# A change to a kernel

A Trainium2 kernel in Tile. Each change is traced through the code before it is run; then its result is given, and at the end why.

## The inputs

From the reference program:

~~~python
D_MODEL = 1024
BATCH = 1
SEQ = 256
DEPTH = 2
GRID_W = 64
CTX_LEN = 256
N_MIXERS = 4
MIX_RET, MIX_NAT, MIX_POOL, MIX_SWA = 0, 1, 2, 3
N_RET = len(range(MIX_RET, DEPTH, N_MIXERS))
N_NAT = len(range(MIX_NAT, DEPTH, N_MIXERS))
N_POOL = len(range(MIX_POOL, DEPTH, N_MIXERS))
N_SWA = len(range(MIX_SWA, DEPTH, N_MIXERS))
EPS = 1e-6
NEG_INF = -1e30
ROPE_BASE = 10000.0
FFN_HIDDEN = 2816
RET_HEADS = 4
RET_QK_DIM = D_MODEL // RET_HEADS
RET_V_DIM = 2 * RET_QK_DIM
RET_CHUNK = 128
NAT_HEADS = 16
NAT_HEAD_DIM = D_MODEL // NAT_HEADS
NAT_KH = 8
NAT_KW = 16
POOL_WINDOWS = (2, 4, 8, 16)
POOL_GROUPS = len(POOL_WINDOWS)
POOL_GROUP_DIM = D_MODEL // POOL_GROUPS
SWA_Q_HEADS = 16
SWA_KV_HEADS = 4
SWA_HEAD_DIM = D_MODEL // SWA_Q_HEADS
SWA_WINDOW = 128
SWA_BLOCK = 128
RMS_EPS = 1e-6
Q_BLOCK = 128
NEG_INF_2 = -1e30
T5_BUCKETS = 32
T5_MAX_EXACT = T5_BUCKETS // 2
T5_MAX_DISTANCE = 1024
DIFF_HEADS = 4
DIFF_HEAD_DIM = 64
MOBA_HEADS = 4
MOBA_HEAD_DIM = 128
def setup_inputs(seed=0):
    out = dict(first_inputs(seed))
    for name, value in second_inputs(seed + 1).items():
        if name != "x":
            out[name + "_2"] = value
    return out
def setup_inputs(seed=0):
    import zlib
    import numpy as np
    out = dict(_drawn_inputs(seed))
    spreads = {}
    factors = {'norm_g': 3.723,
     'ret_gn_g': 8.0,
     'nat_rpb': 8.0,
     'mla_q_norm_2': 5.756,
     'mla_kv_norm_2': 2.858}
    for name, (base, spread) in spreads.items():
        noise = np.random.default_rng([zlib.crc32(name.encode()), seed]).standard_normal(out[name].shape)
        drawn = base * np.exp(spread * noise) if base else spread * noise
        out[name] = jnp.asarray(drawn.astype(out[name].dtype))
    for name, factor in factors.items():
        out[name] = (out[name] * factor).astype(out[name].dtype)
    return out
~~~

## The kernel

This version passes the check below. Parts that the changes do not touch are left out, as marked.

~~~python
import math
from contextlib import ExitStack
from functools import partial
from types import SimpleNamespace
import numpy as np
import concourse.bass as bass
from concourse import mybir
F32 = mybir.dt.float32
F32R = mybir.dt.float32r
BF = mybir.dt.bfloat16
I32 = mybir.dt.int32
AF = mybir.ActivationFunctionType
OP = mybir.AluOpType
AX = mybir.AxisListType
D = 1024
NK = 8
FH = 22
# ... lines 18 to 30 left out
NOP = _Nop()
# ... lines 32 to 39 left out
class Pipe:
# ... lines 41 to 45 left out
    def add(self, stages):
# ... lines 47 to 58 left out
class Prog:
    def __init__(self, nc, tc, ctx, io, plan):
        self.io = io
        self.tc = tc
        self.rec = plan is None
        self.plan = [] if plan is None else plan
        if self.rec:
            self.nc = self.pinned = NOP
# ... lines 67 to 85 left out
        self.bg = []
# ... lines 87 to 89 left out
    def const(self, name, shape, dt=F32):
        if self.rec:
            return NOP
        return self.cpool.tile(shape, dt, name=name)
    def small(self, n, dt=F32):
        if self.rec:
            return NOP
        return self.sm.tile([128, n], dt, name=f"sm{n}")
    def psum(self):
        if self.rec:
            return NOP
        return self.pp.tile([128, 512], F32, name="ps")
    def slot(self, dt=F32):
        if self.rec:
            return NOP
        i = self.free_slots.pop(0)
        t = self.spool.tile([128, 512], dt, name=f"s{i}")
        self.where[id(t)] = (i, t)
        return t
    def rslot(self):
        return self.slot(F32R)
    def free(self, *ts):
        if self.rec:
            return
        for t in ts:
            i, _ = self.where.pop(id(t))
            self.free_slots.append(i)
    STAGE = 3
    SPLIT = 4
    def _dma_to(self, n):
        while self.ndma < min(n, len(self.plan)):
            ap, a, b, _ = self.plan[self.ndma]
            t = self.wst.tile([128, 1024], F32, name="wst")
# ... lines 123 to 126 left out
    def ensure(self, n):
        if self.rec:
            return
        n = min(self.nget + n, len(self.plan))
        while self.nsplit < n:
            i = self.nsplit
            if self.plan[i][3]:
# ... lines 134 to 136 left out
                self.ready[i] = self.staged.pop(i)
# ... lines 138 to 140 left out
            v = self.staged.pop(i)
            a, b = self.plan[i][1:3]
            h = self.wsp.tile([128, 1024], F32R, name="wh")
# ... lines 144 to 146 left out
            self.nc.scalar.activation(h, v, AF.Copy)
# ... lines 148 to 151 left out
    def get(self, ap, a, b, raw=False, ahead=2):
        if self.rec:
            self.plan.append((ap, a, b, raw))
            return (NOP, NOP)
        assert self.plan[self.nget][1:] == (a, b, raw), (self.nget, a, b)
        self.ensure(1 if raw else 1 + ahead)
        r = self.ready.pop(self.nget)
        self.nget += 1
        if self.bg and not raw and ahead:
            self.bg.pop(0)()
        return r
    def drain_bg(self):
        while self.bg:
            self.bg.pop(0)()
    def mm3(self, out, w, x, start, stop):
        mm = self.nc.tensor.matmul
        mm(out, w[0], x[0], start=start, stop=False)
        mm(out, w[0], x[1], start=False, stop=False)
        mm(out, w[1], x[0], start=False, stop=stop)
    def gemm(self, out, w, xs, k0=0, nk=None, first=True, last=True):
        nk = nk or len(xs)
        for i in range(nk):
            self.mm3(out, (w[0][:, i], w[1][:, i]), xs[k0 + i],
                     first and i == 0, last and i == nk - 1)
    def lead(self, src, halves, mm):
        for i, hv in enumerate(halves):
            src.stats(hv)
            src.bcast(hv)
            for k in range(NK):
                src.make(k, hv)
                if i + 1 < len(halves):
                    if k == 3:
                        src.stats(halves[i + 1])
                    if k == 5:
                        src.bcast(halves[i + 1])
                        src.make(0, halves[i + 1])
                mm(k, hv)
    def group(self, chunks, halves, src):
        accs = [self.psum() for _ in chunks]
        def mm(k, hv):
            _, a, b = hv
            hi, lo = src.x[k]
            for p, w in zip(accs, chunks):
                self.mm3(p[:, a:b], (w[0][:, k], w[1][:, k]), (hi[:, a:b], lo[:, a:b]), k == 0, k == NK - 1)
        self.lead(src, halves, mm)
        return src.x, accs
    def tail(self, halves, steps, src):
        for f in steps(halves[0]):
            f()
        s = steps(halves[1])
        for i, f in enumerate(s):
            f()
            if i == (0 if len(s) == 3 else 1):
                src.stats(halves[0])
            if i == (1 if len(s) == 3 else 2):
                src.bcast(halves[0])
                src.make(0, halves[0])
                src.make(1, halves[0])
    def split(self, hi, lo, src, scale=None):
        nc = self.nc
        if scale is None:
            nc.scalar.activation(hi, src, AF.Copy)
            nc.vector.tensor_sub(lo, src, hi.bitcast(F32))
        else:
            nc.scalar.activation(hi, src, AF.Copy, scale=scale)
            nc.vector.scalar_tensor_tensor(lo, src, scale, hi.bitcast(F32), op0=OP.mult, op1=OP.subtract)
    def st_add(self, src, a, b, last=False):
        nc = self.nc
        if self.acc is None:
            self.acc = self.slot()
            nc.scalar.activation(self.acc[:, a:b], src, AF.Square)
        else:
            sq = self.slot()
            nc.scalar.activation(sq[:, a:b], src, AF.Square)
            if last:
                self.acc_last = sq
            else:
                nc.vector.tensor_add(self.acc[:, a:b], self.acc[:, a:b], sq[:, a:b])
                self.free(sq)
    def pow_rstd(self, out, src, n, inv):
        self.nc.vector.tensor_scalar(out, src, inv, EPS, op0=OP.mult, op1=OP.add)
        self.nc.gpsimd.tensor_tensor(out, out, self.mhalf[:, :n], op=OP.pow)
    def st_rstd(self, a, b, last=True):
        nt = (b - a) // 128
        r = self.small(4)
        def sums(x):
            ps = self.psum()
            for t in range(nt):
                self.nc.tensor.matmul(ps[:, t:t + 1], x[:, a + t * 128:a + (t + 1) * 128], self.ones[:, :1],
                                      start=True, stop=True)
            return ps[:, :nt]
        if self.acc_last is None:
            self.pow_rstd(r[:, :nt], sums(self.acc), nt, 1.0 / D)
        else:
            e = self.small(4)
            self.nc.vector.tensor_scalar(e[:, :nt], sums(self.acc), 1.0 / D, EPS, op0=OP.mult, op1=OP.add)
            self.nc.vector.scalar_tensor_tensor(r[:, :nt], sums(self.acc_last), 1.0 / D, e[:, :nt],
                                                op0=OP.mult, op1=OP.add)
            self.nc.gpsimd.tensor_tensor(r[:, :nt], r[:, :nt], self.mhalf[:, :nt], op=OP.pow)
        if last:
            self.free(*[x for x in (self.acc, self.acc_last) if x is not None])
            self.acc = self.acc_last = None
        return r
    def bcast(self, r, nt):
        rb = self.psum()
        for t in range(nt):
            self.nc.tensor.matmul(rb[:, t * 128:(t + 1) * 128], r[:, t:t + 1].to_broadcast([128, 128]),
                                  self.ident, start=True, stop=True)
        return rb
    def ada(self, l, j, halves):
        prog, nc = self, self.nc
        T = halves[-1][2]
        class Src:
            def __init__(self):
                self.x = [None] * NK
                self.r, self.rb, self.done = {}, {}, set()
                self.tiles = []
            def stats(self, hv):
                v, a, b = hv
                if v not in self.r:
                    self.r[v] = prog.st_rstd(a, b, b == T)
            def bcast(self, hv):
                v, a, b = hv
                if v not in self.rb:
                    self.rb[v] = prog.bcast(self.r[v], (b - a) // 128)
            def make(self, k, hv):
                v, a, b = hv
                if (k, v) in self.done:
                    return
                self.done.add((k, v))
                if self.x[k] is None:
                    self.x[k] = prog.rslot(), prog.rslot()
                    self.tiles.extend(self.x[k])
                    self.x[k] = tuple(t[:, :T] for t in self.x[k])
                hi, lo = self.x[k]
                u = prog.slot()
                gs, sh = prog.mp(l, j, 1, k, v), prog.mp(l, j, 0, k, v)
                nc.vector.scalar_tensor_tensor(u[:, a:b], prog.h[k][:, a:b], gs, self.rb[v][:, :b - a],
                                               op0=OP.mult, op1=OP.mult)
                nc.scalar.activation(hi[:, a:b], u[:, a:b], AF.Identity, bias=sh)
                nc.vector.scalar_tensor_tensor(lo[:, a:b], u[:, a:b], sh, hi.bitcast(F32)[:, a:b],
                                               op0=OP.add, op1=OP.subtract)
                prog.free(u)
        return Src()
    def mp(self, l, j, kind, k, v):
        return self.P[l][:, 3 * j + kind, k, v:v + 1]
    def mod_tiles(self, l, group):
        j = group // 3
        nv = 2 if l == 0 or group in (0, 1, 2, 3, 4) else 1
        out = [(l, group, k, nv) for k in range(NK)]
        return out
    def queue_mod(self, groups, skip=0, params=True):
        if self.rec:
            return
        tiles = [x for l, g in groups for x in self.mod_tiles(l, g)][skip:]
        state = {"next": 0, "st": {}}
        def dma(n):
            while state["next"] < min(n, len(tiles)):
                l, g, k, nv = tiles[state["next"]]
                t = self.mst.tile([128, 1024], F32, name="mst")
                self.pinned.sync.dma_start(t, self.io["wm"][l, g * NK + k])
                state["st"][state["next"]] = t
                state["next"] += 1
        def one(i):
            def f():
                dma(i + 2)
                l, g, k, nv = tiles[i]
                t = state["st"].pop(i)
                for v in range(nv):
                    junk = self.junkp.tile([128, 1024], BF, name="junk")
                    self.pinned.vector.scalar_tensor_tensor(
                        junk, t, 1.0, self.sb[:, v], op0=OP.mult, op1=OP.mult,
                        accum_out=self.P[l][:, g, k, v:v + 1])
                if params and k == NK - 1:
                    self.mod_params(l, g, nv)
            return f
        self.bg += [one(i) for i in range(len(tiles))]
    def mod_params(self, l, g, nv):
        nc = self.nc
        p = self.P[l][:, g, :, :nv]
        nc.vector.tensor_add(p, p, self.bm[:, l, g, :].unsqueeze(2).to_broadcast([128, NK, nv]))
        j, kind = divmod(g, 3)
        if kind == 1:
            nc.vector.scalar_tensor_tensor(p, p, 1.0, self.ng[:, l, j, :].unsqueeze(2).to_broadcast([128, NK, nv]),
                                           op0=OP.add, op1=OP.mult)
        elif kind == 2 and j != 1:
            nc.vector.tensor_scalar(p, p, 0.5, None, op0=OP.mult)
    def ffn(self, l, f, j, halves, src, nxt, hook=None):
        nc, io = self.nc, self.io
        T = halves[-1][2]
        G = []
        def evac(a, b):
            s = self.slot()
            nc.scalar.activation(s[:, :T], a[:, :T], AF.Silu)
            nc.vector.tensor_mul(s[:, :T], s[:, :T], b[:, :T])
            if T == 512:
                hi, lo = self.rslot(), self.rslot()
                G.append((hi, lo))
                g = (hi, lo)
            else:
                t = self.rslot()
                G.append((t[:, :T], t[:, T:]))
                gt.append(t)
                g = G[-1]
# ... lines 356 to 366 stand in the diff
                p = self.psum()
                self.gemm(p[:, :T], w, xs)
                ab.append(p)
            evac(*ab)
            if T == 256 and m in hook:
                hook[m]()
        self.free(*src.tiles)
        parts = ((0, 8), (8, 8), (16, 6))
        for m in range(NK - 1 if T == 512 else NK):
            p = self.psum()
            for k0, n in parts:
                w = self.get(io["wout"][l, f, m, :, k0:k0 + n], n, 128)
                self.gemm(p[:, :T], w, G, k0, n, k0 == 0, k0 == 16)
            if m == NK - 1:
                self.ensure(3)
            self.residual(l, j, m, p, halves, True)
            if m == 1 and hook and T == 512:
                hook()
            if m >= 1 and T == 256:
                src = src2 = nxt() if m == 1 else src2
                for k in range(m + 1):
                    src.make(k)
        if T == 512:
            m = NK - 1
            ws = [self.get(io["wout"][l, f, m, :, k0:k0 + n], n, 128, ahead=0) for k0, n in parts]
            p = self.psum()
            def steps(hv):
                _, a, b = hv
                g = [(t[0][:, a:b], t[1][:, a:b]) for t in G]
                def step(w, k0, n):
                    def fn():
                        self.gemm(p[:, a:b], w, g, k0, n, k0 == 0, k0 == 16)
                        if k0 == 16:
                            self.residual(l, j, m, p, [hv], True)
# ... lines 401 to 403 left out
            self.tail(halves, steps, src)
# ... lines 405 to 410 left out
    def residual(self, l, j, m, p, halves, stats):
        for v, a, b in halves:
            self.nc.vector.scalar_tensor_tensor(self.h[m][:, a:b], p[:, a:b], self.mp(l, j, 2, m, v),
                                                self.h[m][:, a:b], op0=OP.mult, op1=OP.add)
        if stats:
            a, b = halves[0][1], halves[-1][2]
            self.st_add(self.h[m][:, a:b], a, b, m == NK - 1 and b - a == 256 and self.tail256)
    def ret_tables(self):
        nc, io = self.pinned, self.io
        d, z, s, t = (self.small(8) for _ in range(4)) if not self.rec else (NOP,) * 4
# ... lines 421 to 423 left out
        nc.gpsimd.dma_start(d, io["dec"].to_broadcast([128, 8]))
        nc.vector.memset(e, math.e)
        nc.vector.scalar_tensor_tensor(z, d, -1.0, d, op0=OP.mult, op1=OP.min)
        nc.gpsimd.tensor_tensor(z, e, z, op=OP.pow)
        nc.vector.tensor_scalar(s, z, 2.0, None, op0=OP.add)
# ... lines 429 to 432 left out
        for n in range(17, 0, -2):
            nc.vector.tensor_mul(t, t, z)
            nc.vector.tensor_scalar(t, t, 1.0 / n, None, op0=OP.add)
        nc.vector.tensor_mul(t, t, s)
        nc.vector.tensor_scalar(d, d, 0.0, None, op0=OP.min)
        nc.vector.scalar_tensor_tensor(lg, t, -2.0, d, op0=OP.mult, op1=OP.add)
        off, neg = self.const("lgoff", [128, 8]), self.const("lgneg", [128, 8])
        nc.vector.tensor_scalar(off, lg, 256.0, None, op0=OP.mult)
        nc.vector.tensor_scalar(neg, lg, -1.0, None, op0=OP.mult)
# ... lines 442 to 444 left out
        for h in range(4):
            f, b = slice(h, h + 1), slice(4 + h, 5 + h)
            row = []
            for jt in range(2):
                x = dif[:, jt * 256:jt * 256 + 256]
                tab, u = self.slot(), self.slot()
                nc.vector.tensor_scalar(u[:, :256], x, lg[:, f], None, op0=OP.mult)
                nc.vector.scalar_tensor_tensor(u[:, :256], x, neg[:, b], u[:, :256], op0=OP.mult, op1=OP.min)
# ... lines 453 to 457 left out
                row.append(tab)
            tabs.append(row)
        self.free(dif)
        self.tabs = tabs
    def ret(self, l, j, src, nxt):
        nc, io = self.nc, self.io
        HV = [(0, 0, 256), (1, 256, 512)]
# ... lines 465 to 470 left out
        H = [dict() for _ in range(4)]
        xs = None
        def rope(p1, p2, scale):
            out = []
            a, b, ta, tb = (self.slot() for _ in range(4))
            nc.scalar.activation(a, p1, AF.Copy, scale=scale)
            nc.scalar.activation(b, p2, AF.Copy, scale=scale)
# ... lines 478 to 483 left out
            for t in (a, b):
                hi, lo = self.rslot(), self.rslot()
# ... lines 486 to 489 left out
        def qk(h):
            nonlocal xs
            if xs is None:
                ch = [self.get(io["rqk"][i, h * 2 + n], NK, 128, ahead=0) for i in range(2) for n in range(2)]
                xs, ps = self.group(ch, HV, src)
            else:
                ps = []
                for i in range(2):
                    for n in range(2):
                        w = self.get(io["rqk"][i, h * 2 + n], NK, 128)
                        ps.append(self.psum())
                        self.gemm(ps[-1], w, xs)
# ... lines 502 to 506 left out
        def tokmajor(i, h):
            ps = [self.psum() for _ in range(4)]
            for c in range(4):
                w = self.get(io["rvg"][i, h, :, 2 * c:2 * c + 2], 2, 512)
                for n in range(2):
                    k = 2 * c + n
                    for t in range(4):
                        x = xs[k] if not self.rec else (NOP, NOP)
                        ts = slice(t * 128, t * 128 + 128)
                        self.mm3(ps[t], (x[0][:, ts], x[1][:, ts]), (w[0][:, n], w[1][:, n]), k == 0, k == NK - 1)
            return ps
        def v(h):
            H[h]["v"] = []
            for p in tokmajor(0, h):
                hi, lo = self.rslot(), self.rslot()
# ... lines 522 to 529 left out
        def scores(h):
            H[h]["a"] = []
            for jt in range(4):
# ... lines 533 to 535 left out
                for d in range(2):
                    kk, qq = H[h]["k"][d], H[h]["q"][d]
                    self.mm3(p[:, :n], (kk[0][:, js], kk[1][:, js]), (qq[0][:, :n], qq[1][:, :n]), d == 0, d == 1)
                tab = tabs[h][jt % 2] if not self.rec else NOP
                s, hi, lo = self.slot(), self.rslot(), self.rslot()
# ... lines 541 to 546 left out
        def o(h):
# ... lines 548 to 551 left out
            for it in range(4):
                p = self.psum()
                jts = range(4) if it < 2 else (2, 3)
                for n, jt in enumerate(jts):
                    A, V = H[h]["a"][jt], H[h]["v"][jt]
                    i = slice(it * 128, it * 128 + 128)
                    self.mm3(p, (A[0][:, i], A[1][:, i]), V, n == 0, n == len(jts) - 1)
# ... lines 559 to 563 left out
            for it in range(4):
                t = H[h]["g"][it] if not self.rec else NOP
                nc.vector.scalar_tensor_tensor(t, ps[it], mv[:, it, 0:1], t, op0=OP.subtract, op1=OP.mult)
                nc.scalar.activation(t, t, AF.Copy, scale=rs[:, it:it + 1])
# ... lines 568 to 570 left out
        def tr(h):
            H[h]["yT"] = []
            for d in range(4):
                p = self.psum()
                for it in range(4):
                    nc.tensor.transpose(p[:, it * 128:it * 128 + 128], H[h]["y"][it][:, d * 128:d * 128 + 128],
                                        self.ident)
                hi, lo = self.rslot(), self.rslot()
# ... lines 579 to 582 left out
        def out(h):
            def part(w, m, hv, stats):
                a, b = hv[0][1], hv[-1][2]
# ... lines 586 to 589 left out
                self.residual(l, j, m, p, hv, stats)
            for mp in range(4 if h < 3 else 2):
                w = self.get(io["rwo"][h, mp], 8, 128)
                for n in range(2):
                    part(w, 2 * mp + n, HV, h == 3)
            if h == 3:
                ws = [self.get(io["rwo"][h, mp], 8, 128, ahead=0) for mp in (2, 3)]
                self.ensure(2)
                nsrc.append(nxt())
                self.tail(HV, lambda hv: [partial(part, ws[m // 2 - 2], m, [hv], True) for m in range(4, NK)],
# ... lines 600 to 618 left out
    def nat(self, l, j, src, nxt):
        nc, io = self.nc, self.io
# ... lines 621 to 624 left out
        xs = src.x
        V = [[] for _ in range(4)]
        def vout(n, ps):
            for t in range(4):
                hi, lo = self.rslot(), self.rslot()
                self.split(hi, lo, ps[t])
                V[t].append((hi, lo))
        def vmm(ps, t, k, w, i):
            ts = slice(t * 128, t * 128 + 128)
            self.mm3(ps[t], (xs[k][0][:, ts], xs[k][1][:, ts]), (w[0][:, i], w[1][:, i]), k == 0, k == NK - 1)
        ps = [self.psum() for _ in range(4)]
        ws = [self.get(io["nv"][0, :, 2 * c:2 * c + 2], 2, 512, ahead=0) for c in range(4)]
        def mm(k, hv):
            for t in (0, 1) if hv[0] == 0 else (2, 3):
# ... lines 639 to 641 left out
        ps = [self.psum() for _ in range(4)]
        for c in range(4):
            w = self.get(io["nv"][1, :, 2 * c:2 * c + 2], 2, 512)
# ... lines 645 to 650 left out
        def proj_k(p):
            w = self.get(io["nqk"][1, p], NK, 128)
            a = self.psum()
            self.gemm(a, w, xs)
            hi, lo = self.rslot(), self.rslot()
# ... lines 656 to 766 left out
        nc, io = self.pinned, self.io
# ... lines 768 to 772 left out
        ps = self.psum()
# ... lines 774 to 862 left out
    def xplain(self, l, n, hsrc):
# ... lines 864 to 866 left out
        class Src:
            x = [None] * NK
            h = staticmethod(hsrc)
            def stats(self, hv):
                pass
            bcast = stats
            def make(self, k, hv):
                hsrc(k)
                g = prog.n2[:, l, n, k:k + 1]
                hi, lo = self.x[k] = prog.pair()
                h = prog.h[k][:, :256]
                nc.scalar.activation(hi, h, AF.Copy, scale=g)
                nc.vector.scalar_tensor_tensor(lo, h, g, hi.bitcast(F32), op0=OP.mult, op1=OP.subtract)
                prog.st_add(h, 0, 256)
# ... lines 881 to 885 left out
    def first_src(self):
        prog, nc = self, self.nc
        self.pairs = []
        class Src:
            x = [None] * NK
            acc = None
            def stats(self, hv):
                pass
            bcast = stats
            def make(self, k, hv=None):
                if self.x[k] is not None:
                    return
                g = prog.gp[:, k:k + 1]
                hi, lo = self.x[k] = prog.pair()
                h = prog.h[k][:, :256]
                nc.scalar.activation(hi, h, AF.Copy, scale=g)
                nc.vector.scalar_tensor_tensor(lo, h, g, hi.bitcast(F32), op0=OP.mult, op1=OP.subtract)
                q = prog.slot()
                nc.scalar.activation(q[:, :256], h, AF.Square, scale=prog.fg[:, k:k + 1])
                if self.acc is None:
                    self.acc = q
                else:
                    nc.vector.tensor_add(self.acc[:, :256], self.acc[:, :256], q[:, :256])
                    prog.free(q)
# ... lines 910 to 923 left out
            def settle(self):
                rb = prog.bcast(self.r1, 2)
# ... lines 926 to 929 left out
    def rms_rows(self, r):
        rb = self.bcast(r, 2)
# ... lines 932 to 934 left out
    def post(self, l, n, Y):
        nc = self.nc
        r = self.st_rstd(0, 256)
        rb = self.bcast(r, 2)
# ... lines 939 to 945 left out
    def block2(self, l, src):
        nc, io = self.nc, self.io
        ch = [self.get(io["w2"][l, m], NK, 128, ahead=0) for m in range(4)]
        xs, acc = self.group(ch, [(0, 0, 256)], src)
        xtiles, self.pairs = self.pairs, []
        r = src.rstd()
        rb = None
# ... lines 953 to 1036 left out
        def mla_q(c):
# ... lines 1038 to 1040 left out
            for h4 in range(4):
# ... lines 1042 to 1046 left out
                t = self.rslot()
# ... lines 1048 to 1050 left out
        def mla_k():
            w = self.get(io["ukn"][l], 8, 128)
            x, e = QK["ckv"], QK["kpe"]
            for h in range(8):
                p = self.psum()
                self.mm3(p[:, :256], (w[0][:, h], w[1][:, h]), (x[:, :256], x[:, 256:]), True, False)
                nc.tensor.matmul(p[:, :256], self.mx, e[:, :256], start=False, stop=False)
                nc.tensor.matmul(p[:, :256], self.mx, e[:, 256:], start=False, stop=True)
                t = self.rslot()
                self.split(t[:, :256], t[:, 256:], p[:, :256])
                QK[f"mk{h}"] = t
        def mla_v():
            w = self.get(io["ukv"][l], 1, 512)
            x = QK["ckv"]
            QK["mv"] = []
            for t in range(2):
# ... lines 1067 to 1069 left out
                self.mm3(p, (x[:, ts], x[:, tl]), (w[0][:, 0], w[1][:, 0]), True, True)
                hi, lo = self.rslot(), self.rslot()
# ... lines 1072 to 1075 left out
        def softmax(ps, bias, sc, es):
            s, sm = self.slot(), self.small(8)
            for o, n, a, b in ((0, 128, 0, 128), (128, 256, 256, 0)):
                nc.vector.scalar_tensor_tensor(s[:, o:o + n], ps[:, a:a + n], sc, bias[:, b:b + n],
                                               op0=OP.mult, op1=OP.add)
            for i, (o, n) in enumerate(((0, 128), (128, 256))):
                nc.vector.tensor_reduce(sm[:, i:i + 1], s[:, o:o + n], axis=AX.X, op=OP.max, negate=True)
            if es != 1.0:
                nc.vector.tensor_scalar(sm[:, 0:2], sm[:, 0:2], es, None, op0=OP.mult)
            for i, (o, n) in enumerate(((0, 128), (128, 256))):
# ... lines 1086 to 1089 left out
        def transposed(s):
            p = self.psum()
            tr = nc.tensor.transpose
            tr(p[:, 0:128], s[:, 0:128], self.ident)
            tr(p[:, 128:256], s[:, 128:256], self.ident)
            tr(p[:, 384:512], s[:, 256:384], self.ident)
            hi, lo = self.rslot(), self.rslot()
# ... lines 1097 to 1101 left out
        def scores(q, k):
            p = self.psum()
            for qt in range(2):
                a = qt * 128
                self.mm3(p[:, qt * 256:qt * 256 + 256], (q[:, a:a + 128], q[:, 256 + a:384 + a]),
                         (k[:, :256], k[:, 256:]), True, True)
            return p
        def pv(out, v, c, t):
            for kt in range(2):
                vv = v[kt] if not self.rec else (NOP, NOP)
                q = slice(256 * kt, 256 * kt + 256)
                self.mm3(out, (vv[0][:, c], vv[1][:, c]), (t[0][:, q], t[1][:, q]), kt == 0, kt == 1)
        def diff(h):
            u = {}
            def S():
# ... lines 1117 to 1122 left out
                if self.rec:
                    q = []
                nc.vector.tensor_scalar(m2[:, 6:8], m2[:, 4:6], self.neglam[:, l:l + 1], None, op0=OP.mult)
                for i, (a, b) in enumerate(((0, 128), (128, 384))):
                    nc.vector.tensor_scalar(s1[:, a:b], s1[:, a:b], m1[:, 4 + i:5 + i], None, op0=OP.mult)
                    nc.vector.scalar_tensor_tensor(s1[:, a:b], s2[:, a:b], m2[:, 6 + i:7 + i], s1[:, a:b],
                                                   op0=OP.mult, op1=OP.add)
# ... lines 1130 to 1134 left out
            def V():
# ... lines 1136 to 1139 left out
                nc.scalar.activation(o[:, :256], p[:, :256], AF.Copy)
# ... lines 1141 to 1150 left out
            def B():
                p = self.bcast(u["r"], 2)
                o = u["o"]
                nc.vector.scalar_tensor_tensor(o[:, :256], o[:, :256], self.sv[:, l, 0:1], p[:, :256],
                                               op0=OP.mult, op1=OP.mult)
                t = self.rslot()
# ... lines 1157 to 1160 left out
        def norm_p(s, sm):
            for i, (a, b) in enumerate(((0, 128), (128, 384))):
                nc.vector.tensor_scalar(s[:, a:b], s[:, a:b], sm[:, 4 + i:5 + i], None, op0=OP.mult)
        def moba(h):
# ... lines 1165 to 1175 left out
            def V():
# ... lines 1177 to 1179 left out
                t = self.rslot()
# ... lines 1181 to 1184 left out
        def mla(h):
# ... lines 1186 to 1196 left out
            def V():
# ... lines 1198 to 1202 left out
                if i:
                    t = self.rslot()
# ... lines 1205 to 1210 left out
        def gate(i):
# ... lines 1212 to 1215 left out
            o = s[:, 256 * (i % 2):256 * (i % 2) + 256] if not self.rec else NOP
            nc.vector.tensor_mul(o, p[:, :256], rb[:, :256])
# ... lines 1218 to 1223 left out
        rb = self.rms_rows(r)
# ... lines 1225 to 1245 left out
        self.free(*xtiles, rb)
# ... lines 1247 to 1251 left out
        for mp in range(4):
            ps = []
            for b in range(3):
                w = self.get(io["wbr"][l, b, mp], 8, 128)
# ... lines 1256 to 1260 left out
            for b in range(3):
                g = GT[b * 4 + mp] if not self.rec else NOP
                nc.vector.scalar_tensor_tensor(g, g, 1.0, ps[b], op0=OP.add, op1=OP.mult)
            g = [GT[b * 4 + mp] if not self.rec else NOP for b in range(3)]
            nc.vector.tensor_add(g[0], g[0], g[1])
            nc.vector.tensor_add(g[0], g[0], g[2])
            hi, lo = self.rslot(), self.rslot()
            nc.scalar.activation(hi, g[0], AF.Copy, scale=0.5)
            nc.vector.scalar_tensor_tensor(lo, g[0], 0.5, hi.bitcast(F32), op0=OP.mult, op1=OP.subtract)
# ... lines 1270 to 1276 left out
    def outs(self, W, parts, X):
        nc = self.nc
        Y = []
        for m in range(NK):
            p = self.psum()
            for i, (k0, n) in enumerate(parts):
                w = self.get(W[m, :, k0:k0 + n], n, 128)
# ... lines 1284 to 1289 left out
            nc.scalar.activation(y, p[:, :256], AF.Copy)
            self.st_add(p[:, :256], 0, 256, m == NK - 1)
        return Y
    def mlp2(self, l, src):
        nc, io = self.nc, self.io
        ch = [self.get(io["wup"][l, m], NK, 128, ahead=0) for m in range(4)]
        xs, acc = self.group(ch, [(0, 0, 256)], src)
# ... lines 1297 to 1299 left out
        def evac(p):
            v, t = self.slot(), self.rslot()
            nc.vector.scalar_tensor_tensor(v[:, :256], p[:, :256], 0.0, rb[:, :256], op0=OP.max, op1=OP.mult)
            nc.scalar.activation(t[:, :256], v[:, :256], AF.Square)
            nc.gpsimd.tensor_mul(v[:, 256:], v[:, :256], v[:, :256])
            nc.vector.tensor_sub(t[:, 256:], v[:, 256:], t.bitcast(F32)[:, :256])
            self.free(v)
            ut.append(t)
            U.append((t[:, :256], t[:, 256:]))
        for m in range(4, 32):
            w = self.get(io["wup"][l, m], NK, 128)
            p = self.psum()
            self.gemm(p[:, :256], w, xs)
            if m == 4:
                rb = self.rms_rows(r)
                for a in acc:
                    evac(a)
            evac(p)
        self.free(*xt, rb)
        Y = self.outs(io["wdn"][l], [(k, 8) for k in (0, 8, 16, 24)], U)
        self.free(*ut)
        return self.xplain(l + 1, 0, self.post(l, 3, Y))
    def start(self):
        nc, io = self.nc, self.io
        c = self.const
        cr = [self.slot() for _ in range(4)]
        for i in range(4):
            nc.sync.dma_start(cr[i][:1, :], io["cb"][:, i // 2, 512 * (i % 2):512 * (i % 2) + 512])
        sp = c("sp", [128, NK, 2])
        nc.sync.dma_start(sp, io["cp"])
        self.ident = c("ident", [128, 128])
        self.ones = c("ones", [128, 2])
        self.mhalf = c("mhalf", [128, 8])
# ... lines 1333 to 1340 stand in the diff
            for i in range(2):
                ps = self.psum()
                nc.tensor.matmul(ps, self.ones[:1, :1].to_broadcast([1, 128]), cr[2 * v + i][:1, :],
                                 start=True, stop=True)
# ... lines 1345 to 1382 stand in the diff
        L = [(0, 0, 256)]
        self.start()
        self.queue_mod([(0, g) for g in (2, 3, 4, 5, 6, 7, 8)])
        ada = lambda l, j, hv: (lambda: self.ada(l, j, hv))
        src = ada(0, 0, LC)()
        src = self.ffn(0, 0, 0, LC, src, ada(0, 1, LC), self.ret_tables)
        if stop == "ffn0":
            return self.dump()
        self.drain_bg()
        self.queue_mod([(1, g) for g in (0, 1, 2, 3, 4, 5, 6, 7, 8)])
        src = self.ret(0, 1, src, ada(0, 2, LC))
        if stop == "ret":
            return self.dump()
        src = self.ffn(0, 1, 2, LC, src, ada(1, 0, LC))
        if stop == "ffn1":
            return self.dump()
        src = self.ffn(1, 0, 0, LC, src, ada(1, 1, LC))
        if stop == "ffn2":
            return self.dump()
        self.drain_bg()
        self.tail256 = True
        src = self.nat(1, 1, src, ada(1, 2, L))
        if stop == "nat":
            return self.dump()
        src = self.ffn(1, 1, 2, L, src, self.first_src, {4: self.prep2, 16: self.prep2_bias})
        if stop == "ffn3":
            return self.dump()
        nl = 1 if stop == "s0" else 2
        for l in range(nl):
            src = self.mlp2(l, self.block2(l, src))
        for k in range(NK):
            src.h(k)
            nc.sync.dma_start(io["out"][:, k], self.h[k][:, :256])
    def dump(self):
        self.drain_bg()
        if not self.rec:
            for k in range(NK):
                self.nc.sync.dma_start(self.io["out"][:, k], self.h[k])
def layout(inputs):
    f = lambda a: np.ascontiguousarray(a)
    g = {k: np.asarray(v) for k, v in inputs.items()}
    o = {}
    h = np.concatenate([g["x"][0], g["ctx"][0]], 0)
    o["hx"] = f(h.T.reshape(NK, 128, 512).transpose(1, 0, 2))
    c2 = np.stack([g["c"][0], g["c_ctx"]])
    o["cb"] = f(c2[None])
    o["cp"] = f(c2.reshape(2, NK, 128).transpose(2, 1, 0))
    o["anti"] = np.ascontiguousarray(np.eye(128, dtype=np.float32)[::-1])
    o["ident"] = np.eye(128, dtype=np.float32)
# ... lines 1432 to 1438 stand in the diff
    o["win"] = tiles(g["ffn_w_in"], NK)
    o["wout"] = tiles(g["ffn_w_out"], FH)
    w = tiles(g["ret_w_in"][0][:, :2048], NK)
    o["rqk"] = w.reshape(2, 8, 128, NK, 128)
    w = g["ret_w_in"][0][:, 2048:].reshape(NK, 128, 2, 4, 512)
    o["rvg"] = f(w.transpose(2, 3, 1, 0, 4))
    w = g["ret_w_out"][0].reshape(4, 4, 128, 4, 2, 128)
    o["rwo"] = f(w.transpose(0, 3, 2, 4, 1, 5).reshape(4, 4, 128, 8, 128))
    o["gn"] = f(g["ret_gn_g"][0].reshape(16, 128).T)
    o["dec"] = f(np.concatenate([g["ret_decay_f"][0], g["ret_decay_b"][0]])[None])
    i = np.arange(256, dtype=np.float32)
    o["dif"] = f((i[None, :] - i[:, None]).reshape(2, 128, 256).transpose(1, 0, 2))
    inv = np.float32(10000.0) ** (-np.arange(0, 256, 2, dtype=np.float32) / np.float32(256))
    ang = (inv[:, None] * i[None, :]).astype(np.float32).astype(np.float64)
    o["rope"] = f(np.stack([np.cos(ang), np.sin(ang)], 1).astype(np.float32))
    w = g["nat_w_qkv"][0]
    o["nqk"] = tiles(w[:, :2048], NK).reshape(2, 8, 128, NK, 128)
    o["nv"] = f(w[:, 2048:].reshape(NK, 128, 2, 512).transpose(2, 1, 0, 3))
    o["nwo"] = tiles(g["nat_w_o"][0], NK)
    c0 = np.clip(np.arange(64) - 8, 0, 48)
    cc = np.arange(64)
    inw = (cc[None] >= c0[:, None]) & (cc[None] < c0[:, None] + 16)
    m = np.where(inw, 0.0, NEG).astype(np.float32)
    rel = np.clip(cc[None] - cc[:, None] + 15, 0, 30)
    rows = (5 - np.arange(2))[:, None] + np.arange(6)[None]
    b = g["nat_rpb"][0][:, rows[:, None, :, None], rel[None, :, None, :]]
    b = np.where(inw[None, None, :, None, :], b, np.float32(0))
    o["rpb"] = f(b.reshape(16, 128, 384))
    o["natmask"] = f(np.concatenate([m, m], 0))
# ... lines 1468 to 1470 left out
    big = 16 + (np.log(np.maximum(n, 1).astype(np.float32) / np.float32(16)) / np.float32(math.log(64.0))
                * np.float32(16)).astype(np.int32)
    b = np.where(n < 16, n, np.minimum(big, 31))
    o["hot"] = f((np.arange(32)[:, None] == b[None]).astype(np.float32))
    o["relmask"] = np.where(d < 0, NEG, 0.0).astype(np.float32)[None]
    q, k = np.arange(128)[:, None], np.arange(256)[None]
    o["tri"] = f(np.where(k > 128 + q, NEG, 0.0).astype(np.float32))
    o["pos"] = f(g["positions_2"]).astype(np.int32, copy=False).reshape(1, 256)
    iv = (10000.0 ** (-np.arange(16, dtype=np.float32) * np.float32(2.0) / np.float32(32))).astype(np.float32)
    rc = np.zeros((128, 4), np.float32)
# ... lines 1481 to 1486 left out
    o["lam"] = f(g["diff_lambda_2"].reshape(1, 512))
    cv = lambda a: a.reshape(2, NK, 128).transpose(2, 0, 1)
    o["n2"] = f(np.stack([cv(g[n + "_2"]) for n in
                          ("norm_mix_pre", "norm_mix_post", "norm_mlp_pre", "norm_mlp_post")], 2))
    o["fg"] = f(g["final_norm_g"].reshape(NK, 128).T)
    o["sv"] = f(np.concatenate([g["diff_subln_2"][None], g["mla_q_norm_2"].reshape(2, 2, 128).transpose(1, 0, 2),
                                g["mla_kv_norm_2"][None]], 0).transpose(2, 1, 0))
    m = np.arange(128)
    o["mx"] = f(((m[:, None] >= 64) & (m[None] >= 64) & (m[:, None] % 32 == m[None] % 32)).astype(np.float32))
    w = g["w_in_2"]
    kpe = w[:, :, 3456:3488]
    z = np.zeros((2, 1024, 64), np.float32)
    kt = np.concatenate([z, kpe, kpe[..., 16:], kpe[..., :16]], -1)
    fm = np.concatenate([w[..., 3072:3456], kt, w[..., 0:1024], w[..., 1536:2560], w[..., 3488:]], -1)
    o["w2"] = tiles(fm, NK)
    v = np.stack([w[..., 1024:1536], w[..., 2560:3072]], 1)
    o["w2v"] = f(v.reshape(2, 2, NK, 128, 512).transpose(0, 1, 3, 2, 4))
    uq = g["mla_w_uq_2"].reshape(2, 256, 8, 96)
    uq = np.concatenate([uq, uq[..., 80:96], uq[..., 64:80]], -1)
    o["uq"] = f(uq.reshape(2, 2, 128, 8, 128).transpose(0, 2, 3, 1, 4).reshape(2, 128, 16, 128))
    kv = g["mla_w_ukv_2"].reshape(2, 128, 8, 128)
    o["ukn"] = f(np.concatenate([kv[..., :64], np.zeros_like(kv[..., 64:])], -1))
    o["ukv"] = f(kv[..., 64:].reshape(2, 128, 1, 512))
    w = g["w_branch_2"].reshape(2, 3, 4, 128, 4, 2, 128)
    o["wbr"] = f(w.transpose(0, 1, 4, 3, 5, 2, 6).reshape(2, 3, 4, 128, 8, 128))
# ... lines 1512 to 1515 left out
def build(nc, tc, ctx, io, stop=None):
# ... lines 1517 to 1520 left out
def kernel(**inputs):
# ... lines 1522 to 1525 left out
    arrays, io = {}, {}
    for name, a in layout(inputs).items():
        arrays["in_" + name] = a
        io[name] = nc.dram_tensor("in_" + name, a.shape, mybir.dt.from_np(a.dtype), kind="ExternalInput").ap()
# ... lines 1530 to 1534 left out
    return np.ascontiguousarray(got.transpose(2, 1, 0).reshape(1, 256, 1024))
~~~

## The check

Each version is built for the chip and then run in the instruction-level simulator with its race detector on. The run must end, and the outputs must be finite and agree with the reference within bounds. A version can fail by a data race, a semaphore race, a deadlock, NaN or inf, wrong values, a read of memory that it has not written, or a refusal by the build. The simulator fills memory that was never written with NaN and refuses most reads of bytes that still belong to an earlier tile. Tile gives a tile its slot at its first write; tiles of one tag take their slots in the order in which the code first writes them, while other ready work may be reordered; a deadlock over slots is found when the kernel is built.

## Change 1, to the kernel above

~~~diff
--- before.py
+++ after.py
@@ -356,11 +356,14 @@
             self.split(g[0], g[1], s[:, :T])
             self.free(s)
         gt = []
-        ch = [self.get(io["win"][l, f, m + 22 * ab], NK, 128, ahead=0) for m in range(2) for ab in range(2)]
-        xs, accs = self.group(ch, halves, src)
-        evac(*accs[:2])
-        evac(*accs[2:])
-        for m in range(2, FH):
+        if (l, f) == (0, 0):
+            xs, accs = self.first_group(halves, src)
+        else:
+            ch = [self.get(io["win"][l, f, m + 22 * ab], NK, 128, ahead=0) for m in range(2) for ab in range(2)]
+            xs, accs = self.group(ch, halves, src)
+        for i in range(0, len(accs), 2):
+            evac(*accs[i:i + 2])
+        for m in range(len(accs) // 2, FH):
             ab = []
             for h in range(2):
                 w = self.get(io["win"][l, f, m + 22 * h], NK, 128)
@@ -1333,8 +1336,6 @@
         nc.vector.memset(self.ones, 1.0)
         nc.vector.memset(self.mhalf, -0.5)
         self.h = [self.slot() for _ in range(NK)]
-        for k in range(NK):
-            nc.sync.dma_start(self.h[k], io["hx"][:, k])
         nc.scalar.activation(sp, sp, AF.Silu)
         self.sb = c("sb", [128, 2, 1024])
         for v in range(2):
@@ -1345,38 +1346,66 @@
                 nc.scalar.activation(self.sb[:, v, 512 * i:512 * i + 512], ps, AF.Silu)
         self.free(*cr)
         self.P = [c(f"P{l}", [128, 9, NK, 2]) for l in range(2)]
-        self.queue_mod([(0, 1)], 4, False)
-        row = [self.slot() for _ in range(3)]
-        pt = self.psum()
-        for n in range(3):
-            ps = self.psum()
-            for q in range(4):
-                w = self.get(io["wms"][n, :, 2 * q:2 * q + 2], 2, 512, raw=True)
-                for i in range(2):
-                    k = 2 * q + i
-                    nc.tensor.matmul(ps[:2, :], sp[:, k], w[:, i], start=k == 0, stop=k == NK - 1) \
-                        if not self.rec else None
-                if (4 * n + q) % 3 == 1 and self.bg:
-                    self.bg.pop(0)()
-                if n == 0 and q == 1:
-                    nc.gpsimd.dma_start(self.ident, io["ident"])
-                    self.ng = c("ng", [128, 2, 3, NK])
-                    nc.gpsimd.dma_start(self.ng, io["ng"])
-                    self.bm = c("bm", [128, 2, 9, NK])
-                    nc.gpsimd.dma_start(self.bm, io["bm"])
-                if n == 1 and q == 0:
-                    for k in range(NK):
-                        self.st_add(self.h[k], 0, 512)
-            nc.scalar.activation(row[n][:2, :], ps[:2, :], AF.Copy)
-            for k in range(4):
-                o = 8 * n + 2 * k
-                nc.tensor.matmul(pt[:, o:o + 2], row[n][:2, k * 128:(k + 1) * 128], self.ident[:2, :2],
-                                 start=True, stop=True)
-        nc.vector.tensor_copy(self.P[0][:, 0].rearrange("p a b -> p (a b)"), pt[:, :16])
-        nc.vector.tensor_copy(self.P[0][:, 1, :4].rearrange("p a b -> p (a b)"), pt[:, 16:24])
-        self.mod_params(0, 0, 2)
-        self.mod_params(0, 1, 2)
-        self.free(*row)
+        s4, sel = self.rslot(), self.slot()
+        s4v = s4[:, :32].rearrange("p (k v) -> p k v", v=4)
+        nc.scalar.activation(s4v[:, :, :2], sp, AF.Copy)
+        nc.vector.tensor_sub(s4v[:, :, 2:], sp, s4v[:, :, :2].bitcast(F32))
+        ps = self.psum()
+        self.mod_block(0, sp, None, ps)
+        nc.gpsimd.dma_start(self.ident, io["ident"])
+        nc.gpsimd.dma_start(sel[:4, :2], io["sel"])
+        self.ng = c("ng", [128, 2, 3, NK])
+        nc.gpsimd.dma_start(self.ng, io["ng"])
+        self.bm = c("bm", [128, 2, 9, NK])
+        nc.gpsimd.dma_start(self.bm, io["bm"])
+        for k in range(NK):
+            nc.sync.dma_start(self.h[k], io["hx"][:, k])
+        for k in range(NK):
+            self.st_add(self.h[k], 0, 512)
+        self.mod_rows(0, 2, self.ident, ps)
+        self.s4, self.s4v, self.sel = s4, s4v, sel
+    def mod_block(self, n, s, s4, ps):
+        nc, io = self.nc, self.io
+        for q in range(4):
+            w = self.get(io["wms"][n, :, 2 * q:2 * q + 2], 2, 512, raw=s4 is None, ahead=0)
+            for i in range(2):
+                k = 2 * q + i
+                if s4 is None:
+                    nc.tensor.matmul(ps[:2, :], s[:, k], w[:, i] if not self.rec else NOP, start=k == 0, stop=k == NK - 1)
+                else:
+                    nc.tensor.matmul(ps[:4, :], s4[:, k], w[0][:, i], start=k == 0, stop=False)
+                    nc.tensor.matmul(ps[:4, :], s4[:, k], w[1][:, i], start=False, stop=k == NK - 1)
+    def mod_rows(self, n, nr, sel, ps):
+        nc = self.nc
+        row = self.slot()
+        nc.scalar.activation(row[:nr, :], ps[:nr, :], AF.Copy)
+        pt = ps
+        for i in range(4):
+            nc.tensor.matmul(pt[:, 2 * i:2 * i + 2], row[:nr, i * 128:(i + 1) * 128], sel[:nr, :2],
+                             start=True, stop=True)
+        p = self.P[0][:, :2, 2 * n:2 * n + 2, :]
+        pt = pt[:, :8].rearrange("p (a b c) -> p a b c", a=2, b=2)
+        nc.vector.tensor_add(p, pt, self.bm[:, 0, :2, 2 * n:2 * n + 2].unsqueeze(3).to_broadcast([128, 2, 2, 2]))
+        p = p[:, 1]
+        nc.vector.scalar_tensor_tensor(p, p, 1.0, self.ng[:, 0, 0, 2 * n:2 * n + 2].unsqueeze(2).to_broadcast([128, 2, 2]),
+                                       op0=OP.add, op1=OP.mult)
+        self.free(row)
+    def first_group(self, halves, src):
+        rb = self.bcast(self.st_rstd(0, 512), 4)
+        src.rb = {v: rb[:, a:b] for v, a, b in halves}
+        pm = self.psum()
+        accs = [self.psum() for _ in range(6)]
+        for k in range(NK):
+            for hv in halves:
+                src.make(k, hv)
+            w = self.get(self.io["wfirst"][k], 6, 128, ahead=0)
+            for i, p in enumerate(accs):
+                self.mm3(p, (w[0][:, i], w[1][:, i]), src.x[k], k == 0, k == NK - 1)
+            if k % 2 == 0 and k < NK - 2:
+                self.mod_block(k // 2 + 1, None, self.s4v, pm)
+                self.mod_rows(k // 2 + 1, 4, self.sel, pm)
+        self.free(self.s4, self.sel)
+        return src.x, accs
     def run(self, stop=None):
         nc, io = self.nc, self.io
         LC = [(0, 0, 256), (1, 256, 512)]
@@ -1432,7 +1461,11 @@
     o["ng"] = f(g["norm_g"].reshape(2, 3, NK, 128).transpose(3, 0, 1, 2))
     o["bm"] = f(g["b_mod"].reshape(2, 9, NK, 128).transpose(3, 0, 1, 2))
     wm = g["w_mod"]
-    o["wms"] = f(wm[0][:, :1536].reshape(NK, 128, 3, 512).transpose(2, 1, 0, 3))
+    w = wm[0][:, :2048].reshape(NK, 128, 2, 4, 256)
+    o["wms"] = f(w.transpose(3, 1, 0, 2, 4).reshape(4, 128, NK, 512))
+    w = g["ffn_w_in"][0, 0].reshape(NK, 128, 2, 22, 128)[:, :, :, :3]
+    o["wfirst"] = f(w.transpose(0, 1, 3, 2, 4).reshape(NK, 128, 6, 128))
+    o["sel"] = np.concatenate([np.eye(2, dtype=np.float32)] * 2)
     o["wm"] = f(wm.transpose(0, 2, 1).reshape(2, 72, 128, 1024))
     col = lambda w, nk: w.reshape(w.shape[:-2] + (nk, 128, w.shape[-1] // 128, 128))
     tiles = lambda w, nk: f(np.moveaxis(col(w, nk), (-4, -3, -2, -1), (-2, -3, -4, -1)))
~~~

### Trace

1. Hunks in order.
 - `ffn`: for (0,0) calls `first_group`; the evac loop runs over `len(accs)`, and m starts at `len(accs) // 2`.
 - `start`, first part: the eight `hx` loads leave their place.
 - `start`, second part: the raw three-row loop, its bg queue and `row` slots go. New are `s4` (F32R slot), `sel` (slot), one PSUM tile, block 0, the constants, then the `hx` loads and `st_add`.
 - New methods: `mod_block`, `mod_rows`, `first_group` (PSUM tag `ps`; pools `wst`, `wsp`, slots).
 - `layout`: `wms` becomes [4,128,8,512]; `wfirst` [8,128,6,128] and `sel` [4,2] are new.

2. Layout of `wms`. `reshape(NK, 128, 2, 4, 256)` makes column = kind*1024 + n*256 + c, and `transpose(3, 1, 0, 2, 4)` gives [n,p,k,kind,c]. Row columns 0..255 are therefore kind 0 and 256..511 kind 1, for feature chunks 2n and 2n+1.
 In `mod_rows`, i=0,1 are kind 0 and i=2,3 kind 1. `pt[:, 2*i:2*i+2]` puts (kind, chunk, v) at 4a+2b+c, which is what `"p (a b c) -> p a b c"` reads. The target `P[0][:, :2, 2n:2n+2, :]` is [128,2,2,2]. The bias view [128,2,2] with `unsqueeze(3)` broadcasts to it. Kind 1 then takes (p+1)*ng, as `mod_params` does for group 1; kind 0 takes only the bias. The values match.

3. Layout of `wfirst`. Index = m*2 + ab after `transpose(0, 1, 3, 2, 4)`, with m in 0..2. `evac(*accs[i:i + 2])` receives (a,b) of m=0,1,2, and the loop resumes at m=3. `get(..., 6, 128)` is a size already used by the (16,6) parts of `wout`.

4. Arithmetic of the split. Do four rows sum properly? `s4v[:, k]` is [128,4]: hi v0, hi v1, lo v0, lo v1. The matmuls with w[0] and w[1] accumulate all four products. `sel` is two stacked eye(2), so column v gets row v plus row v+2. Start is set only at k==0 on the w[0] matmul, stop at k==7 on the w[1] one. `row` and `sel` are both F32, K=4 at partition 0. In `start` nr is 2, with `ident[:2,:2]`. The sum is right.

5. Operands. `s4v[:, :, :2]` is written by ACT in F32R, and the lo columns by VectorE from `sp` and the F32 bitcast, both [128,8,2]. All 32 columns are written before `s4v[:, k]` is read. Both matmul operands are F32R in blocks 1..3 and F32 in block 0 (`raw=s4 is None`). `tensor_add(p, pt, ...)` has one PSUM input, the other in SBUF, within the limit the Trainium skill gives for VectorE. `gpsimd` takes DMAs and the existing pow on SBUF. A four-column F32R stationary operand is new; the Trainium skill does not say it is barred, and the M=4 output stays in quadrant 0.

6. Who writes P before `make` reads it? Block 0 in `start` fills chunks 0 and 1. In `first_group`, k=0 runs block 1 (chunks 2,3), k=2 block 2 (4,5), k=4 block 3 (6,7); k=6 is stopped by `k < NK - 2`. `make(2)` follows block 1 in code, `make(6)` block 3. Every read has an earlier writer, and Tile orders these through P's access history.
 `self.ident`, `ng`, `bm` and `sel` are loaded before `mod_rows(0, ...)` in code order, and `h[k]` before `st_add`.

7. PSUM slots. First writes in `first_group`: the sums tile of `st_rstd`, `rb`, six accumulators at k=0, then `pm` in block 1. The sums tile's only reader is `pow_rstd`'s `tensor_scalar`, which precedes `rb`, so it is released independently of the later ones. The tiles of `start` are also finished. Live together: rb + 6 + pm = 8, exactly the eight banks. Does anything else ask for a bank in the loop? `make` takes slots only; `mod_rows` sets `pt = ps`; `get` with ahead=0 fails `if self.bg and not raw and ahead`, so no background work runs, and that work uses no PSUM anyway. The pool's `bufs` stands in lines left out; fewer than eight would stop the build. No other PSUM pool shows in the printed lines. After the loop `rb` has its last read in `make(7)`, `pm` in block 3's add, and the accs in `evac`, so m=3 gets banks.

8. Reuse of one bank for row and transpose. ACT copies `ps[:nr, :]` to `row`; the four small matmuls read `row`, so they come after that copy and overwrite columns 0..7. Each has start=True, and the Trainium skill's PSUM page says this clears bits over the bank and not data, so the earlier column pairs survive for the add. The next block's first matmul with start=True overwrites `ps[:4, :]` after the add's read, an overlap Tile tracks. Its k=0 w[1] matmul finds the bits set and adds. No other group shares the bank: `pm` and each acc have their own. Blocks between mm3 groups therefore clear no bits of the accumulators.

9. Sums and broadcast. `st_rstd(0, 512)`: nt=4, `r` from `small(4)`, `mhalf` is [128,8]. `last=True` frees `acc`; `acc_last` is untouched because `st_add` passes no `last`. `bcast(r, 4)` fills 512 columns. `src.rb` holds views [0:256] and [256:512], and `make` takes `[:, :b - a]` of each, correctly relative. `src.x[k]` is set by the first half with T=512 and both halves are made before `mm3`.

10. Plan consistency. The recording pass runs the same calls: 4 raw (2,512), then (6,128), four (2,512), and so on. The raw tuple case is handled by `w[:, i] if not self.rec else NOP`. Slices of NOP and the rearrange on it occur in old code as well (`P[0]...rearrange`). The assert compares (a,b,raw), equal in both passes. Only one converted chunk is held at a time, where four were held before, so `wh` is under less strain.

11. Slots. In the loop: 8 h, 16 x, s4, sel, u, row, about 28. Later the same `ffn` holds 8 + 16 + 44, so the free list is long enough. `s4` and `sel` are freed after their last matmul. Each slot's next user writes after readers that stand earlier in code, so no cycle forms.

12. Background work. The old queue (0,1) had four items and four pops; both are gone, and P's group 1 is now fully written by `mod_rows`. The (0,2..8) queue has 56 items. `ffn` now gives 2*19 + 21 = 59 pops with ahead=2. Group 2 is ready long before `residual`, and groups 3 and 4 before `nxt`. `drain_bg` follows.

13. Weighing. No fault was found. The riskiest access is `pm`, the eighth bank, written as block and as transpose between the accumulations; it closes on `pt = ps` and the release of the sums tile, given eight buffers. The remaining doubts are the unseen pool depth and the narrow F32R stationary operand. The forecast is a pass.

Verdict before the run: it passes the check (chance of passing: 85 in 100).

### Result

The version passed the check.

## Why change 1 passed

A near version deadlocked:

~~~text
DeadlockException: Deadlock detected!
Tile ps_251 (needed by I-258, InstMatmult from kernel.py::1376) is waiting for a slot of tag 'ps' (without tag= or offset=, a tile's tag is its name) of pool 'psum' (bufs=8); all of that tag's slots are held by ps_187, ps_188, ps_189, ps_190, ps_191, ps_192, ps_205, ps_208.
Tile wh_311 (needed by I-313, InstActivation from kernel.py::147) is waiting for a slot of tag 'wh' (without tag= or offset=, a tile's tag is its name) of pool 'wsp' (bufs=4); all of that tag's slots are held by wh_252, wh_262, wh_272, wh_282.
[cut]
~~~

From that version to this one:

~~~diff
--- before.py
+++ after.py
@@ -1351,5 +1351,6 @@
         nc.scalar.activation(s4v[:, :, :2], sp, AF.Copy)
         nc.vector.tensor_sub(s4v[:, :, 2:], sp, s4v[:, :, :2].bitcast(F32))
-        self.mod_block(0, sp, None)
+        ps = self.psum()
+        self.mod_block(0, sp, None, ps)
         nc.gpsimd.dma_start(self.ident, io["ident"])
         nc.gpsimd.dma_start(sel[:4, :2], io["sel"])
@@ -1362,9 +1363,8 @@
         for k in range(NK):
             self.st_add(self.h[k], 0, 512)
-        self.mod_rows(0, 2, self.ident)
+        self.mod_rows(0, 2, self.ident, ps)
         self.s4, self.s4v, self.sel = s4, s4v, sel
-    def mod_block(self, n, s, s4):
+    def mod_block(self, n, s, s4, ps):
         nc, io = self.nc, self.io
-        ps = self.psum()
         for q in range(4):
             w = self.get(io["wms"][n, :, 2 * q:2 * q + 2], 2, 512, raw=s4 is None, ahead=0)
@@ -1376,10 +1376,9 @@
                     nc.tensor.matmul(ps[:4, :], s4[:, k], w[0][:, i], start=k == 0, stop=False)
                     nc.tensor.matmul(ps[:4, :], s4[:, k], w[1][:, i], start=False, stop=k == NK - 1)
-        self.row, self.rowp = self.slot(), ps
-    def mod_rows(self, n, nr, sel):
+    def mod_rows(self, n, nr, sel, ps):
         nc = self.nc
-        row, ps = self.row, self.rowp
+        row = self.slot()
         nc.scalar.activation(row[:nr, :], ps[:nr, :], AF.Copy)
-        pt = self.psum()
+        pt = ps
         for i in range(4):
             nc.tensor.matmul(pt[:, 2 * i:2 * i + 2], row[:nr, i * 128:(i + 1) * 128], sel[:nr, :2],
@@ -1393,9 +1392,8 @@
         self.free(row)
     def first_group(self, halves, src):
+        rb = self.bcast(self.st_rstd(0, 512), 4)
+        src.rb = {v: rb[:, a:b] for v, a, b in halves}
+        pm = self.psum()
         accs = [self.psum() for _ in range(6)]
-        for hv in halves:
-            src.stats(hv)
-        for hv in halves:
-            src.bcast(hv)
         for k in range(NK):
             for hv in halves:
@@ -1405,6 +1403,6 @@
                 self.mm3(p, (w[0][:, i], w[1][:, i]), src.x[k], k == 0, k == NK - 1)
             if k % 2 == 0 and k < NK - 2:
-                self.mod_block(k // 2 + 1, None, self.s4v)
-                self.mod_rows(k // 2 + 1, 4, self.sel)
+                self.mod_block(k // 2 + 1, None, self.s4v, pm)
+                self.mod_rows(k // 2 + 1, 4, self.sel, pm)
         self.free(self.s4, self.sel)
         return src.x, accs
~~~

The tightest place is the PSUM pool; the near version's message gives it `bufs=8`. Each `accs` tile is held until its `evac` after k=7, and `rb` until `make(7)`. Here `bcast(self.st_rstd(0, 512), 4)` fills one tile for both halves, and `pm` is passed to every `mod_block` and `mod_rows` in the loop, where `pt = ps`: 1 + 6 + 1 = 8.

The near version broadcast each half separately, two `rb` tiles, and `mod_block` opened its own `ps`: 6 + 2 + 1 = 9, with a separate `pt` still to come. Its message shows that: ps_187 to ps_192 are likely the accumulators, ps_205 and ps_208 the two broadcasts, and ps_251, needed by an `InstMatmult`, the block's tile.

The `wh` line likely closes the cycle: wh_252 to wh_282 are probably block 1's four weight chunks, unable to be consumed, so k=1's `wfirst` chunk cannot be converted and the accumulators never finish. The rule is in the message: a tile waits until a slot of its tag is released.

The values hold in the code: `wms` columns, `wfirst` index and the stacked `sel` agree with their readers.

The trace in hindsight. Step 7 decided it: "rb + 6 + pm = 8, exactly the eight banks", with `pt = ps` and no background work in the loop. It rested on the pool depth in left-out lines; the message confirms `bufs=8`. Step 11's 28 slots and step 12's 56 items and 59 pops recount correctly.

Step 10's "Only one converted chunk is held at a time" describes code order, not what the scheduler may hold: the near run held four `wh` tiles of four. How many this version holds at once is not shown. 

The pass settles in the simulator the doubt about the four-column F32R operand; for the chip it settles nothing.

To carry over. When work that needs its own PSUM tile is interleaved into a loop whose accumulators stay live to the end, count accumulators, broadcast tiles and the new tile against the pool's `bufs`, and check whether stalled blocks hold weight slots the accumulators need.
